# A change to a kernel

A Trainium2 kernel in Tile. Each change is traced through the code before it is run; then its result is given, and at the end why.

## The inputs

From the reference program:

~~~python
D_MODEL = 1024
BATCH = 1
SEQ = 256
DEPTH = 1
CHUNK = 64
CONV_DIM = D_MODEL
CONV_WIDTH = 31
GLA_HEADS = 4
GLA_DK = D_MODEL // 2
GLA_DV = D_MODEL
GLA_HK = GLA_DK // GLA_HEADS
GLA_HV = GLA_DV // GLA_HEADS
GATE_RANK = 16
GATE_TAU = 16.0
N_GROUPS = 8
EXPERTS_PER_GROUP = 8
N_EXPERTS = N_GROUPS * EXPERTS_PER_GROUP
TOP_K = 2
D_EXPERT = D_MODEL // 2
MOE_BLOCK = 128
LN_EPS = 1e-5
RMS_EPS = 1e-6
DEEPNORM_ALPHA = (2.0 * DEPTH) ** 0.25
DEEPNORM_BETA = (8.0 * DEPTH) ** -0.25
IN_SPLITS = (CONV_DIM, CONV_DIM, GLA_DK, GLA_DK, GLA_DV, GLA_DV, GATE_RANK, D_MODEL, D_MODEL)
D_IN_PROJ = sum(IN_SPLITS)
PLE_DIM = 256
EPS = 1e-6
LRU_WIDTH = 1024
LRU_BLOCKS = 8
LRU_BLOCK = LRU_WIDTH // LRU_BLOCKS
LRU_CONV = 4
LRU_C = 8.0
N_HEADS = 8
HEAD_DIM = 128
N_KV_HEADS = 2
GROUP = N_HEADS // N_KV_HEADS
ATTN_WIDTH = N_HEADS * HEAD_DIM
KV_WIDTH = N_KV_HEADS * HEAD_DIM
IDX_HEADS = 8
IDX_DIM = 64
TOPK_MAX = 256
Q_BLOCK = 128
N_BUCKETS = 32
MAX_DISTANCE = 128
D_FF = 3072
def setup_inputs(seed=0):
    out = dict(first_inputs(seed))
    for name, value in second_inputs(seed + 1).items():
        if name != "x":
            out[name + "_2"] = value
    return out
def setup_inputs(seed=0):
    import zlib
    import numpy as np
    out = dict(_drawn_inputs(seed))
    spreads = {}
    factors = {'b_in': 3.885,
     'conv_b': 3.681,
     'conv_ln_g': 2.86,
     'conv_ln_b': 5.34,
     'b_conv_out': 4.132,
     'b_gate_up': 3.554,
     'gla_norm_g': 3.708,
     'b_router_group': 6.873,
     'b_router_expert': 7.423,
     'lru_conv_b_2': 4.165,
     'lru_ba_2': 64.0,
     'lru_bx_2': 43.147,
     'q_norm_2': 8.0,
     'k_norm_2': 8.0,
     'ffn_conv_b_2': 8.0,
     'ple_norm_2': 7.568}
    for name, (base, spread) in spreads.items():
        noise = np.random.default_rng([zlib.crc32(name.encode()), seed]).standard_normal(out[name].shape)
        drawn = base * np.exp(spread * noise) if base else spread * noise
        out[name] = __import__('jax').numpy.asarray(drawn.astype(out[name].dtype))
    for name, factor in factors.items():
        out[name] = (out[name] * factor).astype(out[name].dtype)
    return out
~~~

## The kernel

This version passes the check below. Parts that the changes do not touch are left out, as marked.

~~~python
import math
from contextlib import ExitStack
import numpy as np
import concourse.bass as bass
import concourse.tile as tile
from concourse import mybir
F32 = mybir.dt.float32
F32R = mybir.dt.float32r
I32 = mybir.dt.int32
U32 = mybir.dt.uint32
AF = mybir.ActivationFunctionType
ALU = mybir.AluOpType
AX = mybir.AxisListType
PSUM = bass.MemoryType.PSUM
T = 256
D = 1024
P = 128
KC = D // P
NT = T // P
ALPHA = 2.0 ** 0.25
LN_EPS = 1e-5
RMS_EPS = 1e-6
CW = 31
N_EXP = 64
CAP = 32
N_BLK = 15
N_RING = (4, 9, 4)
def _wT(w):
    n = w.shape[1]
    return np.ascontiguousarray(w.reshape(8, P, n // 256, 256).transpose(2, 1, 0, 3)).reshape(-1, P, 2048)
def _wK(w):
    k, n = w.shape
    return np.ascontiguousarray(w.reshape(k // 512, 4, P, n // 512, 512).transpose(3, 0, 2, 1, 4)).reshape(-1, P, 2048)
def _pcol(v):
    v = np.asarray(v)
    lead = int(np.prod(v.shape[:-1])) if v.ndim > 1 else 1
    a = v.reshape(lead, -1, P)
    return a.transpose(2, 1, 0).reshape(P, -1)
VEC = {}
ROW = {}
CON = {}
def _pack(spec, parts):
    off = 0
    for name, n in parts:
        spec[name] = (off, n)
        off += n
    return off
NVEC = _pack(VEC, [
# ... lines 49 to 53 left out
NROW = _pack(ROW, [
    ("b_k", 512), ("b_v", 1024), ("b_out", 1024),
    ("ln1_g", 1024), ("ln1_b", 1024), ("ln2_g", 1024), ("ln2_b", 1024),
    ("mix_norm", 1024), ("ffn_norm", 1024), ("ple_norm", 1024),
])
NCON = _pack(CON, [("ident", 128), ("sl", 128), ("su", 128), ("cind", 2), ("iota", 64), ("causal", 128), ("buck", 384)])
# ... lines 60 to 66 left out
    def put(name, a):
        o, n = CON[name]
        c[:, o:o + n] = a
# ... lines 70 to 83 left out
def layout(inp):
# ... lines 85 to 90 left out
    def col(n):
        return w_in[:, OFF1[n][0]:OFF1[n][1]]
    def b1(n):
        return g["b_in"][0][OFF1[n][0]:OFF1[n][1]]
# ... lines 95 to 113 left out
    w2 = g["w_in_2"][0]
    lx, lg, qq, kk, vv, qi, ki, wi, ga, gb = np.split(w2, np.cumsum([1024, 1024, 1024, 256, 256, 512, 64, 8, 1024])[:9], axis=1)
    ga, lb = _wT(ga), _wT(g["w_lru_br_2"][0])
    parts = [_wT(lx), _wK(np.concatenate([kk, vv], 1)), _wT(qq), _wT(qi), _wT(lg),
             ga[0:2], lb[0:2], ga[2:4], lb[2:4], _wT(gb), _wT(g["w_attn_br_2"][0]), _wK(g["w_out_2"][0])]
    up = _wT(g["w_up_2"][0])
    for i in range(12):
# ... lines 121 to 141 left out
    out["vec"] = np.ascontiguousarray(np.concatenate([_pcol(vec[n]) for n in VEC], 1))
    row = {
        "b_k": b1("k"), "b_v": b1("v"), "b_out": g["b_out"][0],
        "ln1_g": g["ln1_g"][0], "ln1_b": g["ln1_b"][0],
        "ln2_g": g["ln2_g"][0], "ln2_b": g["ln2_b"][0],
        "mix_norm": g["mix_norm_2"][0], "ffn_norm": g["ffn_norm_2"][0], "ple_norm": g["ple_norm_2"][0],
    }
    out["row"] = np.ascontiguousarray(np.concatenate([row[n] for n in ROW])[None, :])
    out["con"] = consts()
    return out
class Builder:
    def __init__(self, tc, I, ctx, probe=None):
        self.tc, self.nc, self.I = tc, tc.nc, I
# ... lines 155 to 158 left out
        pool = lambda **k: ctx.enter_context(tc.tile_pool(**k))
        self.cpool = pool(name="cpool", bufs=1)
        self.ring = pool(name="ring", bufs=N_RING[0])
        self.small = pool(name="small", bufs=2)
        self.psum = pool(name="psum", bufs=8, space=PSUM)
        self.vec = self.cpool.tile([P, NVEC], F32, tag="vec", name="vec")
        self.con = self.cpool.tile([P, NCON], F32, tag="con", name="con")
        self.ones = self.cpool.tile([P, P], F32, tag="ones", name="ones")
        self.mhalf = self.cpool.tile([P, 8], F32, tag="mhalf", name="mhalf")
        self.x1 = self.cpool.tile([P, NT, D], F32, tag="x1", name="x1")
        self.acc = self.cpool.tile([P, NT, D], F32, tag="acc", name="acc")
        self.gain = self.cpool.tile([P, D], F32, tag="gain", name="gain")
        self.rb = self.cpool.tile([P, 8, T], F32, tag="rb", name="rb")
    def nm(self, s):
        self.n += 1
        return f"{s}_{self.n}"
    def t(self, pool, shape, tag, dt=F32, bufs=None):
        kw = {} if bufs is None else {"bufs": bufs}
        return pool.tile(shape, dt, tag=tag, name=self.nm(tag), **kw)
    def ps(self):
        return self.t(self.psum, [P, 512], "ps")
    def v(self, name, i=0, n=1):
        o, _ = VEC[name]
        return self.vec[:, o + i:o + i + n]
    def c(self, name):
        o, n = CON[name]
        return self.con[:, o:o + n]
    def row(self, pool, name, tag=None, n=None, bufs=None):
        o, w = ROW[name]
        t = self.t(pool, [P, w], tag or name, bufs=bufs)
        self.nc.sync.dma_start(t, self.I["row"][0:1, o:o + w].to_broadcast([P, w]))
        return t
    def spread_row(self, pool, name):
        nc = self.nc
        o, w = ROW[name]
        t = self.t(pool, [P, w], name)
        nc.scalar.dma_start(t[0:1, :], self.I["row"][0:1, o:o + w])
        for c in range(0, w, 512):
            ps = self.ps()
            nc.tensor.matmul(ps, self.ones[0:1, :], t[0:1, c:c + 512], start=True, stop=True)
            nc.scalar.copy(t[:, c:c + 512], ps)
        return t
    def load_gain(self, name):
        o, w = ROW[name]
        self.nc.sync.dma_start(self.gain, self.I["row"][0:1, o:o + w].to_broadcast([P, w]))
    def load(self, src, pool=None):
        w = self.t(pool or self.ring, [P, 2048], "w")
        self.nc.sync.dma_start(w, src)
        return w
    def next_w(self):
        self.wi += 1
        return self.load(self.W[self.wi - 1])
    def pump(self, n=None):
        if n is None:
            while self.fg or self.bg:
                (self.fg or self.bg).pop(0)()
            return
        if self.fg:
            self.fg.pop(0)()
        for _ in range(min(n, len(self.bg))):
            self.bg.pop(0)()
    def split(self, src, shape, pool, tag="hl"):
        nc = self.nc
        hi = self.t(pool, shape, tag + "h", F32R, bufs=3)
        lo = self.t(pool, shape, tag + "l", F32R, bufs=2)
        nc.scalar.copy(hi, src)
        nc.vector.tensor_tensor(lo, src, hi.bitcast(F32), ALU.subtract)
        self.pump(self.npump)
        return hi, lo
    def split_psum(self, hi, lo, ps):
        self.nc.scalar.copy(hi, ps)
        self.nc.vector.tensor_tensor(lo, ps, hi.bitcast(F32), ALU.subtract)
# ... lines 231 to 266 left out
    def rpow(self, out, src, scale, eps):
        n = out.shape[-1]
        t = self.t(self.small, [P, n], "rp")
        self.nc.vector.tensor_scalar(t, src, scale, eps, ALU.mult, ALU.add)
        self.nc.gpsimd.tensor_tensor(out, t, self.mhalf[:, :n], ALU.pow)
    def ln_stats(self, st, t, c, y):
        self.nc.vector.bn_stats(st[:, t, c, :], y)
    def layer_norm(self, st, t, y, out, g, b):
        nc = self.nc
        mv = self.t(self.small, [P, 2], "bmv")
        nc.vector.bn_aggr(mv, st[:, t].rearrange("p a b -> p (a b)"))
        rs = self.t(self.small, [P, 1], "brs")
        self.rpow(rs, mv[:, 1:2], 1.0, LN_EPS)
        for c in range(2):
            cs = slice(c * 512, (c + 1) * 512)
            nc.vector.scalar_tensor_tensor(out[:, cs], y[:, cs], mv[:, 0:1], g[:, cs], ALU.subtract, ALU.mult)
        for c in range(2):
            cs = slice(c * 512, (c + 1) * 512)
            nc.vector.scalar_tensor_tensor(out[:, cs], out[:, cs], rs, b[:, cs], ALU.mult, ALU.add)
    def setup(self):
        nc, I = self.nc, self.I
        cp = self.cpool
        self.wsm = self.t(cp, [P, KC, 88], "wsm")
        self.rel = self.t(cp, [32, 8], "rel")
        nc.scalar.dma_start(self.wsm, I["wsm"].rearrange("p (k c) -> p k c", k=KC))
        nc.scalar.dma_start(self.vec, I["vec"])
        nc.scalar.dma_start(self.con, I["con"])
        nc.scalar.dma_start(self.rel, I["rel"])
        nc.vector.memset(self.ones, 1.0)
        nc.vector.memset(self.mhalf, -0.5)
    def block1(self):
        nc, I, tc = self.nc, self.I, self.tc
        self.W, self.wi = I["w1"], 0
        ident = self.c("ident")
        with ExitStack() as es:
            self.hl = es.enter_context(tc.tile_pool(name="hl1", bufs=3, side="right"))
            late = es.enter_context(tc.tile_pool(name="late", bufs=2, side="right"))
            front = es.enter_context(ExitStack())
            s = front.enter_context(tc.tile_pool(name="s1", bufs=5))
            g4 = front.enter_context(tc.tile_pool(name="g4", bufs=1))
            def s8(shape, dt=F32):
                return self.t(s, shape, "s", dt)
            def q4(shape, dt=F32):
                return self.t(g4, shape, "q", dt, bufs=7)
            def e2(shape):
                return self.t(g4, shape, "e", bufs=2)
            self.nq = 7
            xt = self.t(self.ring, [P, 2048], "w")
            nc.sync.dma_start(xt, I["xT"])
            xtv = xt.rearrange("p (k t) -> p k t", k=KC)
# ... lines 317 to 337 left out
            def dec1():
                for t in range(NT):
                    ps = self.ps()
                    lps.append(ps)
                    nc.tensor.matmul(ps, fl[0:17, t * P:(t + 1) * P], gup[0:17, 0:512], start=True, stop=True)
                    nc.scalar.activation(ed[:, t, :], ps, AF.Abs)
                nc.scalar.activation(ed, ed, AF.Exp, scale=-1.0)
            def dec2():
                nc.scalar.activation(ed, ed, AF.Ln, bias=1.0)
                for t in range(NT):
                    nc.vector.scalar_tensor_tensor(la[:, t, :], lps[t], 0.0, ed[:, t, :], ALU.min, ALU.subtract)
                self.probe("la", la)
            def dec3():
                for t in range(NT):
                    ps = self.ps()
                    nc.tensor.matmul(ps, self.c("sl"), la[:, t, :], start=True, stop=True)
                    nc.scalar.activation(ed[:, t, :], ps, AF.Exp, scale=1.0 / 16.0)
            def dec4():
                ps = self.ps()
                psd = ps[:, 0:16].rearrange("p (h n) -> p h n", h=4)
                for h in range(4):
                    for t in range(NT):
                        nc.tensor.matmul(psd[:, h, 2 * t:2 * t + 2], la[:, t, h * P:(h + 1) * P], self.c("cind"), start=True, stop=True)
                nc.scalar.activation(dec, psd, AF.Exp, scale=1.0 / 16.0)
# ... lines 362 to 365 left out
            def conv(m):
                for j in reversed(range(CW)):
                    wj = self.vec[:, cw + m * CW + j:cw + m * CW + j + 1]
                    d = CW - 1 - j
                    a = acc[:, m, d:]
                    if d == 0:
                        self.bg.append(lambda a=a, wj=wj: nc.vector.tensor_scalar(
                            a, u[:, m, :], wj, self.v("conv_b", m), ALU.mult, ALU.add))
                    else:
                        self.bg.append(lambda a=a, wj=wj, d=d: nc.vector.scalar_tensor_tensor(
                            a, u[:, m, :T - d], wj, a, ALU.mult, ALU.add))
            pa = {}
            def ev_g(j, o):
                sg = e2([P, 2, T])
                for i in range(2):
                    m = 2 * j + i
                    nc.scalar.activation(sg[:, i, :], o[:, i, :], AF.Sigmoid, bias=self.v("b_g", m))
                    nc.vector.scalar_tensor_tensor(u[:, m, :], pa[j][:, i, :], self.v("b_a", m), sg[:, i, :], ALU.add, ALU.mult)
                    conv(m)
# ... lines 385 to 388 left out
            kt = q4([P, NT, 512])
            bk = self.row(g4, "b_k", "e", bufs=2)
            def ev_k(t, o):
                nc.vector.tensor_tensor(kt[:, t, :], o, bk, ALU.add)
                nc.vector.tensor_tensor(kt[:, t, :], kt[:, t, :], ed[:, t, :], ALU.mult)
            self.proj_tok(2, xh, xl, ev_k)
            qt = q4([P, 4, T])
            def ev_q(j, o):
                for i in range(2):
                    m = 2 * j + i
                    nc.scalar.activation(qt[:, m, :], o[:, i, :], AF.Identity, bias=bqs[:, m:m + 1], scale=128.0 ** -0.5)
            self.proj_T(2, xh, xl, ev_q)
            rT = s8([P, 8, T])
            def ev_r(j, o):
                for i in range(2):
                    m = 2 * j + i
                    nc.scalar.activation(rT[:, m, :], o[:, i, :], AF.Silu, bias=self.v("b_r", m))
                    nc.scalar.activation(rT[:, m, :], rT[:, m, :], AF.Copy, scale=self.v("gla_g", m))
            self.proj_T(4, xh, xl, ev_r)
            vt = self.x1
            bv = self.row(g4, "b_v", "q", bufs=7)
            for c in range(2):
                cs = slice(c * 512, (c + 1) * 512)
                self.proj_tok(2, xh, xl, lambda t, o: nc.vector.tensor_tensor(vt[:, t, cs], o, bv[:, cs], ALU.add))
            oh, ol = self.t(late, [P, 8, T], "m", F32R), self.t(late, [P, 8, T], "m", F32R)
            states, pso, rso = [], {}, {}
            def state(n):
# ... lines 416 to 447 left out
            def outT(t, hp):
                og = e2([P, 512])
                for i in range(2):
                    nc.scalar.activation(og[:, i * 256:(i + 1) * 256], pso[t, hp][:, i * 256:(i + 1) * 256], AF.Copy,
                                         scale=rso[t][:, 2 * hp + i:2 * hp + i + 1])
                ps = self.ps()
                for i in range(4):
                    nc.tensor.transpose(ps[:, i * P:(i + 1) * P], og[:, i * P:(i + 1) * P], ident)
                fs, ts = slice(4 * hp, 4 * hp + 4), slice(t * P, (t + 1) * P)
                y = e2([P, 4, P])
                nc.vector.tensor_tensor(y, ps.rearrange("p (i t) -> p i t", i=4), rT[:, fs, ts], ALU.mult)
                self.split_psum(oh[:, fs, ts], ol[:, fs, ts], y)
            self.fg += [lambda: state(0), lambda: state(1), lambda: outs(0), lambda: state(2), lambda: state(3), lambda: outs(1)]
            self.fg += [lambda t=t, hp=hp: outT(t, hp) for t in range(NT) for hp in range(2)]
            def gate(b0):
                sg = [q4([P, 4, T]) for _ in range(2)]
                def ev(j, o):
                    for k in range(2):
                        b = b0 + 2 * j + k
                        nc.scalar.activation(sg[j // 2][:, 2 * (j % 2) + k, :], o[:, k, :], AF.Tanh, bias=hb[:, b:b + 1], scale=0.5)
                self.proj_T(4, xh, xl, ev)
                return sg
# ... lines 470 to 473 left out
            self.pump()
            self.probe("conv", acc)
            zs = []
            self.conv_norm(acc, s8, g4, zs)
            m1 = s8([P, 8, T])
            self.proj_T(4, oh, ol, lambda j, o: nc.vector.scalar_tensor_tensor(
                m1[:, 2 * j:2 * j + 2, :], sgb[j // 2][:, 2 * (j % 2):2 * (j % 2) + 2, :], 1.0, o, ALU.add, ALU.mult))
            self.pump()
            zh, zl = zs
            mh, ml = self.t(late, [P, 8, T], "m", F32R), self.t(late, [P, 8, T], "m", F32R)
            def ev_c(j, o):
                sv = sga[j // 2][:, 2 * (j % 2):2 * (j % 2) + 2, :]
                js = slice(2 * j, 2 * j + 2)
                yc = e2([P, 2, T])
                for k in range(2):
                    nc.scalar.activation(yc[:, k, :], o[:, k, :], AF.Identity, bias=self.v("b_co", 2 * j + k))
                nc.vector.scalar_tensor_tensor(sv, sv, 1.0, yc, ALU.add, ALU.mult)
                nc.vector.tensor_tensor(m1[:, js, :], m1[:, js, :], sv, ALU.add)
                nc.scalar.copy(mh[:, js, :], m1[:, js, :])
                nc.vector.tensor_tensor(ml[:, js, :], m1[:, js, :], mh[:, js, :].bitcast(F32), ALU.subtract)
            self.proj_T(4, zh, zl, ev_c)
            self.probe("merged", m1)
            front.close()
            self.moe_ctx = ExitStack()
            self.ring2 = self.moe_ctx.enter_context(tc.tile_pool(name="ring2", bufs=N_RING[1]))
            self.load_gain("mix_norm")
            x1 = self.x1
            nc.sync.dma_start(x1, I["x"].rearrange("p (t d) -> p t d", t=NT))
            bo = self.row(late, "b_out", bufs=1)
            ln = self.rb.rearrange("p h (a b) -> p (h a) b", a=1).rearrange("p h b -> p (h b)")
            for i, n in enumerate(("ln1_g", "ln1_b")):
                o, w = ROW[n]
                nc.sync.dma_start(ln[:, i * D:(i + 1) * D], I["row"][0:1, o:o + w].to_broadcast([P, w]))
            for t in range(NT):
                nc.vector.scalar_tensor_tensor(x1[:, t, :], x1[:, t, :], ALPHA, bo, ALU.mult, ALU.add)
            st = self.t(self.small, [P, NT, 2, 6], "bst", bufs=1)
            def ev_o(c, t, o):
                xc = x1[:, t, c * 512:(c + 1) * 512]
                nc.vector.scalar_tensor_tensor(xc, o, 0.5, xc, ALU.mult, ALU.add)
                self.ln_stats(st, t, c, xc)
            for c in range(2):
                self.proj_tok(2, mh, ml, lambda t, o: ev_o(c, t, o))
            for t in range(NT):
                self.layer_norm(st, t, x1[:, t, :], x1[:, t, :], ln[:, 0:D], ln[:, D:2 * D])
            self.probe("x1", x1)
    def conv_norm(self, acc, s8, g4, zs):
        nc = self.nc
        bc = lambda v: v.rearrange("p (o t) -> p o t", o=1).to_broadcast([P, 4, T])
        mean, rstd = self.t(g4, [P, T], "mean"), self.t(g4, [P, T], "rstd")
        pv = []
        def n1():
            ps = self.ps()
            for m in range(8):
                nc.tensor.matmul(ps[:, :T], self.ones, acc[:, m, :], start=(m == 0), stop=(m == 7))
            nc.scalar.mul(mean, ps[:, :T], 1.0 / D)
            pv.append(self.ps())
        def n2(h):
            hs = slice(4 * h, 4 * h + 4)
            nc.vector.tensor_tensor(acc[:, hs, :], acc[:, hs, :], bc(mean), ALU.subtract)
            sq = self.t(g4, [P, 4, T], "q", bufs=self.nq)
            nc.scalar.activation(sq, acc[:, hs, :], AF.Square)
            for m in range(4):
                nc.tensor.matmul(pv[0][:, :T], self.ones, sq[:, m, :], start=(h == 0 and m == 0), stop=(h == 1 and m == 3))
        def n3():
            nc.vector.tensor_scalar(rstd, pv[0][:, :T], 1.0 / D, LN_EPS, ALU.mult, ALU.add)
            nc.scalar.activation(rstd, rstd, AF.Sqrt)
            nc.vector.reciprocal(rstd, rstd)
            zs.extend([s8([P, 8, T], F32R), s8([P, 8, T], F32R)])
        def n4(h):
            zh, zl = zs
            hs = slice(4 * h, 4 * h + 4)
            nc.vector.tensor_tensor(acc[:, hs, :], acc[:, hs, :], bc(rstd), ALU.mult)
            for m in range(4 * h, 4 * h + 4):
                nc.scalar.activation(acc[:, m, :], acc[:, m, :], AF.Silu, bias=self.v("cln_b", m), scale=self.v("cln_g", m))
            nc.scalar.copy(zh[:, hs, :], acc[:, hs, :])
            nc.vector.tensor_tensor(zl[:, hs, :], acc[:, hs, :], zh[:, hs, :].bitcast(F32), ALU.subtract)
        self.fg += [n1, lambda: n2(0), lambda: n2(1), n3, lambda: n4(0), lambda: n4(1)]
    def route(self, q):
        nc = self.nc
        ident = self.c("ident")
        x1T = self.acc.rearrange("p t (k c) -> p (t k) c", c=T)
        for t in range(NT):
            for b in range(2):
                ps = self.ps()
                for i in range(4):
                    f = 4 * b + i
                    nc.tensor.transpose(ps[:, i * P:(i + 1) * P], self.x1[:, t, f * P:(f + 1) * P], ident)
                eng = nc.vector.tensor_copy if t and b else nc.scalar.copy
                eng(x1T[:, 4 * b:4 * b + 4, t * P:(t + 1) * P], ps.rearrange("p (i t) -> p i t", i=4))
        ps = self.ps()
        for k in range(KC):
            nc.tensor.matmul(ps[:72, :T], self.wsm[:, k, 16:88], x1T[:, k, :], start=(k == 0), stop=(k == KC - 1))
        lgT = self.t(q, [72, T], "lgT")
        nc.scalar.activation(lgT, ps[:72, :T], AF.Identity, bias=self.v("b_rt")[0:72])
        ps = self.ps()
        for t in range(NT):
            nc.tensor.transpose(ps[:, t * 72:(t + 1) * 72], lgT[:, t * P:(t + 1) * P], ident[0:72, 0:72])
        lg = self.t(q, [P, NT, 72], "lg")
        nc.vector.tensor_copy(lg, ps[:, :NT * 72].rearrange("p (t c) -> p t c", t=NT))
        def sm(shape, tag):
            return self.t(q, shape, tag)
        B8 = [P, NT, 8]
        last = lambda a: a.rearrange("p (t o) -> p t o", o=1).to_broadcast(B8)
        io8 = self.c("iota")[:, 0:8].rearrange("p (o e) -> p o e", o=1).to_broadcast(B8)
        cand = sm(B8, "cand")
        im = sm([P, NT], "im")
        def first_max(src, tag):
            m, oh = sm([P, NT], tag + "m"), sm(B8, tag + "o")
            nc.vector.tensor_reduce(m, src, AX.X, ALU.max)
            nc.vector.tensor_tensor(cand, src, last(m), ALU.is_equal)
            nc.vector.scalar_tensor_tensor(cand, cand, -100.0, io8, ALU.mult, ALU.add)
            nc.vector.tensor_reduce(im, cand, AX.X, ALU.min)
            nc.vector.tensor_tensor(oh, cand, last(im), ALU.is_equal)
            return m, oh
        gl = lg[:, :, 0:8]
        gm, oh = first_max(gl, "g")
        tmp = sm([P, NT, 8, 8], "tmp")
        for t in range(NT):
            nc.vector.tensor_tensor(tmp[:, t], lg[:, t, 8:72].rearrange("p (g e) -> p e g", g=8),
                                    oh[:, t, :].rearrange("p (o g) -> p o g", o=1).to_broadcast([P, 8, 8]), ALU.mult)
        el = sm(B8, "el")
        nc.vector.tensor_reduce(el, tmp, AX.X, ALU.add)
        v1, e1 = first_max(el, "a")
        nc.vector.scalar_tensor_tensor(el, e1, -3.0e38, el, ALU.mult, ALU.add)
        v2, e2 = first_max(el, "b")
        ee = sm(B8, "ee")
        nc.vector.tensor_tensor(ee, e1, e2, ALU.add)
        ind = sm([P, NT, 64], "ind")
        def spread(out, e, t):
            nc.vector.tensor_tensor(out.rearrange("p (g e) -> p g e", g=8),
                                    oh[:, t, :].rearrange("p (g o) -> p g o", o=1).to_broadcast([P, 8, 8]),
                                    e[:, t, :].rearrange("p (o e) -> p o e", o=1).to_broadcast([P, 8, 8]), ALU.mult)
        for t in range(NT):
            spread(ind[:, t, :], ee, t)
        rk = self.rk
        ps = self.ps()
        nc.tensor.matmul(ps[:, 0:64], self.c("su"), ind[:, 0, :], start=True, stop=True)
        nc.tensor.matmul(ps[:, 64:128], self.c("su"), ind[:, 1, :], start=True, stop=False)
        nc.tensor.matmul(ps[:, 64:128], self.ones, ind[:, 0, :], start=False, stop=True)
        nc.vector.scalar_tensor_tensor(rk, ps[:, 0:128].rearrange("p (t e) -> p t e", t=NT), 1.0, ind, ALU.add, ALU.mult)
        nc.vector.tensor_scalar(rk, rk, -1.0, None, ALU.add)
        d, se, w1 = sm([P, NT], "d"), sm([P, NT], "se"), sm([P, NT], "w1")
        ex = sm(B8, "ex")
        nc.vector.tensor_tensor(ex, gl, last(gm), ALU.subtract)
        nc.scalar.activation(ex, ex, AF.Exp)
# ... lines 619 to 626 left out
        for t in range(NT):
            spread(self.wt[:, t, :], e1, t)
        ps = self.ps()
        nc.tensor.matmul(ps[:, :64], self.ones, ind[:, 0, :], start=True, stop=False)
        nc.tensor.matmul(ps[:, :64], self.ones, ind[:, 1, :], start=False, stop=True)
        cnt = sm([P, 64], "cnt")
        nc.vector.tensor_copy(cnt, ps[:, :64])
        self.probe("rk", rk)
        self.probe("wt", self.wt)
        return cnt
    def gather(self, G, xg, ne):
        nc = self.nc
        n = ne * CAP
        for k in range(KC):
            ps = self.ps()
            for t in range(NT):
                nc.tensor.matmul(ps[:, :n], self.x1[:, t, k * P:(k + 1) * P], G[:, t, :n], start=(t == 0), stop=(t == NT - 1))
            eng = nc.scalar.copy if k % 2 else nc.vector.tensor_copy
            eng(xg[:, k, :n], ps[:, :n])
    def expert(self, wts, xg, c0, ys, r0, q):
        nc = self.nc
        pa = self.ps()
        for k in range(KC):
            w = wts[k // 2][:, (k % 2) * 1024:(k % 2 + 1) * 1024]
            for j in range(4):
                nc.tensor.matmul(pa[j * 32:(j + 1) * 32, :256], xg[:, k, c0:c0 + CAP], w[:, j * 256:(j + 1) * 256],
                                 start=(k == 0), stop=(k == KC - 1), tile_position=(0, j * 32), skip_group_check=True)
        h = self.t(q, [64, 256], "h")
        nc.scalar.activation(h, pa[0:64, :256], AF.Silu)
        nc.vector.tensor_tensor(h, h, pa[64:128, :256], ALU.mult)
        pt = self.ps()
        for i in range(2):
            nc.tensor.transpose(pt[:, i * 64:(i + 1) * 64], h[:, i * P:(i + 1) * P], self.c("ident")[0:64, 0:64])
        hT = self.t(q, [P, 2, 2, CAP], "hT")
        nc.vector.tensor_copy(hT, pt[:, 0:128].rearrange("p (i a c) -> p i a c", i=2, a=2))
        py = self.ps()
        for k in range(4):
            w = wts[4 + k // 2][:, (k % 2) * 1024:(k % 2 + 1) * 1024]
            for j in range(4):
                nc.tensor.matmul(py[j * 32:(j + 1) * 32, :256], hT[:, k % 2, k // 2, :], w[:, j * 256:(j + 1) * 256],
                                 start=(k == 0), stop=(k == 3), tile_position=(0, j * 32), skip_group_check=True)
        for j in range(4):
            eng = nc.scalar.copy if j % 2 else nc.vector.tensor_copy
            eng(ys[r0:r0 + CAP, j * 256:(j + 1) * 256], py[j * 32:(j + 1) * 32, :256])
    def combine(self, WT, ys, rows=P, st=None):
        nc = self.nc
        for t in range(NT):
            for c in range(2):
                ps = self.ps()
                cs = slice(c * 512, (c + 1) * 512)
                nc.tensor.matmul(ps, WT[:rows, t * P:(t + 1) * P], ys[:rows, cs], start=True, stop=True)
                nc.vector.tensor_tensor(self.acc[:, t, cs], self.acc[:, t, cs], ps, ALU.add)
                if st is not None:
                    self.ln_stats(st, t, c, self.acc[:, t, cs])
    def moe(self):
        nc, tc = self.nc, self.tc
        wm = self.I["wm"]
        with ExitStack() as es:
            es.enter_context(self.moe_ctx)
            pool = lambda **k: es.enter_context(tc.tile_pool(side="right", **k))
            q = pool(name="mq", bufs=2)
            s = pool(name="ms", bufs=1)
            self.rk = self.t(s, [P, NT, 64], "rk", bufs=1)
            self.wt = self.t(s, [P, NT, 64], "wt", bufs=1)
            r3 = es.enter_context(ExitStack())
            ring3 = r3.enter_context(tc.tile_pool(name="ring3", bufs=N_RING[2], side="right"))
            with tc.tile_pool(name="mr", bufs=1, side="right") as mr:
                cnt = self.route(mr)
                rk, wt = self.rk, self.wt
                for t in range(NT):
                    nc.scalar.mul(self.acc[:, t, :], self.x1[:, t, :], ALPHA)
                tabs = self.moe_rest_tables(cnt, s)
            iota = self.c("iota")
            turn = [self.ring] * N_RING[0] + [self.ring2] * N_RING[1] + [ring3] * N_RING[2]
            def load(src, i):
                return self.load(src, turn[i % len(turn)])
            lg, lb = self.spread_row(s, "ln2_g"), self.spread_row(s, "ln2_b")
            nl = 0
            for g in range(16):
                gs = slice(g * 4, (g + 1) * 4)
                G = self.t(s, [P, NT, 4 * CAP], "G")
                W = self.t(s, [P, NT, 4 * CAP], "W")
                for t in range(NT):
                    Gv = G[:, t].rearrange("p (e c) -> p e c", c=CAP)
                    nc.vector.tensor_tensor(
                        Gv, iota[:, 0:CAP].rearrange("p (o c) -> p o c", o=1).to_broadcast([P, 4, CAP]),
                        rk[:, t, gs].rearrange("p (e o) -> p e o", o=1).to_broadcast([P, 4, CAP]), ALU.is_equal)
                    nc.vector.tensor_tensor(
                        W[:, t].rearrange("p (e c) -> p e c", c=CAP), Gv,
                        wt[:, t, gs].rearrange("p (e o) -> p e o", o=1).to_broadcast([P, 4, CAP]), ALU.mult)
                xg = self.t(s, [P, KC, 4 * CAP], "xg")
                self.gather(G, xg, 4)
                ps = self.ps()
                for t in range(NT):
                    nc.tensor.transpose(ps[:, t * P:(t + 1) * P], W[:, t, :], self.c("ident"))
                WT = self.t(s, [P, T], "WT")
                nc.scalar.copy(WT, ps[:, :T])
                ys = self.t(s, [P, D], "ys")
                for i in range(4):
                    e = 4 * g + i
                    wts = [load(wm[e, j], nl + j) for j in range(6)]
                    nl += 6
                    self.expert(wts, xg, i * CAP, ys, i * CAP, q)
                    if 5 * e < T:
                        self.early_bias(5 * e, min(5, T - 5 * e), self.rel)
                if g == 15:
                    self.moe_rest(tabs, rk, wt, s, q, load)
                    st = self.t(self.small, [P, NT, 2, 6], "bst", bufs=1)
                    self.combine(WT, ys, st=st)
                else:
                    self.combine(WT, ys)
            self.probe("ffn", self.acc)
            ss = self.t(self.small, [P, NT, 2], "rss")
            for t in range(NT):
                self.layer_norm(st, t, self.acc[:, t, :], self.x1[:, t, :], lg, lb)
                for c in range(2):
                    self.sq_half(ss, t, c)
            self.probe("x2", self.x1)
            r3.close()
            return ss
    def moe_rest_tables(self, cnt, s):
        nc = self.nc
        f = lambda tag: self.t(s, [P, 64], tag, bufs=1)
        nb, st, en, tmp = f("nb"), f("nbs"), f("nbe"), f("nbt")
        nc.vector.tensor_scalar(nb, cnt, float(CAP), None, ALU.is_gt)
        for m in range(2, T // CAP):
            nc.vector.tensor_scalar(tmp, cnt, float(CAP * m), None, ALU.is_gt)
            nc.vector.tensor_tensor(nb, nb, tmp, ALU.add)
        nc.vector.tensor_tensor_scan(en, self.ones[:, 0:64], nb, 0.0, ALU.mult, ALU.add)
        nc.vector.tensor_tensor(st, en, nb, ALU.subtract)
        tot = self.t(s, [P, 1], "ntot", I32, bufs=1)
        nc.vector.tensor_copy(tot, en[:, 63:64])
        jc = self.t(s, [P, 1], "jc", bufs=1)
        nc.vector.memset(jc, 0.0)
        return st, en, tot, jc
    def moe_rest(self, tabs, rk, wt, s, q, load):
        nc, tc = self.nc, self.tc
        st, en, tot, jc = tabs
        iota = self.c("iota")
        total = nc.values_load(tot[0:1, 0:1], min_val=0, max_val=N_BLK)
        with tc.For_i(0, total, 1):
            S = self.t(s, [P, 64], "rS", bufs=1)
            a = self.t(s, [P, 64], "ra", bufs=1)
            nc.vector.tensor_scalar(S, st, jc, None, ALU.is_le)
            nc.vector.tensor_scalar(a, en, jc, None, ALU.is_gt)
            nc.vector.tensor_tensor(S, S, a, ALU.mult)
            ef = self.t(s, [P, 2], "ref", bufs=1)
            ei = self.t(s, [P, 1], "rei", I32, bufs=1)
            nc.vector.tensor_tensor(a, S, iota, ALU.mult)
            nc.vector.tensor_reduce(ef[:, 0:1], a, AX.X, ALU.add)
            nc.vector.tensor_copy(ei, ef[:, 0:1])
            nc.vector.tensor_scalar(a, st, jc, -1.0, ALU.subtract, ALU.mult)
            nc.vector.scalar_tensor_tensor(a, a, 1.0, S, ALU.add, ALU.mult)
            nc.vector.tensor_reduce(ef[:, 1:2], a, AX.X, ALU.add)
            nc.vector.tensor_scalar(ef[:, 1:2], ef[:, 1:2], float(CAP), None, ALU.mult)
            G = self.t(s, [P, NT, CAP], "rG", bufs=1)
            Wr = self.t(s, [P, NT, CAP], "rW", bufs=1)
            rw = self.t(s, [P, NT, 2], "rrw", bufs=1)
            for t in range(NT):
                for i, src in enumerate((rk, wt)):
                    nc.vector.tensor_tensor(a, S, src[:, t, :], ALU.mult)
                    nc.vector.tensor_reduce(rw[:, t, i:i + 1], a, AX.X, ALU.add)
                nc.vector.tensor_tensor(rw[:, t, 0:1], rw[:, t, 0:1], ef[:, 1:2], ALU.subtract)
                nc.vector.tensor_scalar(G[:, t, :], iota[:, 0:CAP], rw[:, t, 0:1], None, ALU.is_equal)
                nc.vector.tensor_scalar(Wr[:, t, :], G[:, t, :], rw[:, t, 1:2], None, ALU.mult)
            nc.vector.tensor_scalar(jc, jc, 1.0, None, ALU.add)
            e = nc.sync.value_load(ei[0:1, 0:1], min_val=0, max_val=N_EXP - 1)
            wts = [load(self.I["wm"][bass.ds(e, 1), j].rearrange("o p c -> (o p) c"), j) for j in range(6)]
            xg = self.t(s, [P, KC, 4 * CAP], "xg")
            self.gather(G, xg, 1)
            ps = self.ps()
            for t in range(NT):
                nc.tensor.transpose(ps[0:CAP, t * P:(t + 1) * P], Wr[:, t, :], self.c("ident"))
            WT = self.t(s, [P, T], "rWT", bufs=1)
            nc.vector.tensor_copy(WT[0:CAP, :], ps[0:CAP, :T])
            ys = self.t(self.ring2, [P, 2048], "w")[:, 0:D]
            self.expert(wts, xg, 0, ys, 0, q)
            self.combine(WT, ys, CAP)
    def early_bias(self, j0, n, rel):
        nc = self.nc
        o, _ = CON["buck"]
        ps = self.ps()
        for i in range(n):
            j = j0 + i
            x = 127 - j if j < 128 else 127 + 128 - (j - 128)
            nc.tensor.matmul(ps[:, i * 8:(i + 1) * 8], self.con[0:32, o + x:o + x + P], rel, start=True, stop=True)
        nc.vector.tensor_copy(self.rb[:, :, j0:j0 + n], ps[:, :n * 8].rearrange("p (j h) -> p h j", h=8))
    def sq_half(self, ss, t, c):
        j = self.ps()
        self.nc.scalar.activation(j, self.x1[:, t, c * 512:(c + 1) * 512], AF.Square, scale=D ** -0.5, accum_out=ss[:, t, c:c + 1])
    def rms_T(self, ss, s8, q):
        nc = self.nc
# ... lines 819 to 824 left out
        for t in range(NT):
            xs = self.t(q, [P, D], "q", bufs=self.nq)
            for b in range(2):
                bs = slice(b * 512, (b + 1) * 512)
                nc.vector.scalar_tensor_tensor(xs[:, bs], self.x1[:, t, bs], rs[:, t:t + 1], self.gain[:, bs], ALU.mult, ALU.mult)
                ps = self.ps()
                for i in range(4):
# ... lines 832 to 853 left out
    def ple(self, c):
        nc = self.nc
        w = self.t(self.ring, [P, 2048], "w")
        nc.sync.dma_start(w[:, 0:1536], self.I["wpp"][c])
        pss = []
        for t in range(NT):
            pss.append(self.ps())
            for k in range(2):
                nc.tensor.matmul(pss[t], w[:, D + k * T + t * P:D + k * T + (t + 1) * P], w[:, k * 512:(k + 1) * 512],
                                 start=(k == 0), stop=(k == 1))
        return pss
    def block2(self, out, ss):
        nc, I, tc = self.nc, self.I, self.tc
        self.W, self.wi = I["w2"], 0
        x = self.x1
        ident = self.c("ident")
        def q4(shape, dt=F32):
            return self.t(qp, shape, "q", dt)
        with ExitStack() as es:
            self.hl = es.enter_context(tc.tile_pool(name="hl2", bufs=3))
            s = es.enter_context(tc.tile_pool(name="s2", bufs=6))
            inner = es.enter_context(ExitStack())
            qp = inner.enter_context(tc.tile_pool(name="q2", bufs=7))
            self.nq = 7
            def s8(shape, dt=F32):
                return self.t(s, shape, "s", dt)
            c8 = self.t(self.small, [P, 8], "c8", bufs=1)
            self.softplus_neg(c8, self.v("lam", 0, 8))
# ... lines 882 to 885 left out
            xh, xl = self.rms_T(ss, s8, qp)
            self.load_gain("ffn_norm")
            at = inner.enter_context(tc.tile_pool(name="at", bufs=1))
            bg = self.bg.append
# ... lines 890 to 893 left out
            def gates(m):
                ua, r, ii = lr[m // 4]
                i = m % 4
                ps = self.ps()
                nc.tensor.matmul(ps[:, 0:T], wab[:, m, :], ua[:, i, :], start=True, stop=True)
                nc.tensor.matmul(ps[:, T:2 * T], wab[:, 8 + m, :], ua[:, i, :], start=True, stop=True)
                nc.scalar.activation(r[:, i, :], ps[:, 0:T], AF.Sigmoid, bias=self.v("ba", m))
                nc.scalar.activation(ii[:, i, :], ps[:, T:2 * T], AF.Sigmoid, bias=self.v("bx", m))
            def tanhs(g):
                ua, r, ii = lr[g]
                nc.vector.tensor_tensor(ii, ii, ua, ALU.mult)
                for i in range(4):
                    nc.scalar.activation(ua[:, i, :], r[:, i, :], AF.Tanh, scale=c8[:, 4 * g + i:4 * g + i + 1])
            def exps(g):
                ua, r, ii = lr[g]
                for i in range(4):
                    nc.scalar.activation(r[:, i, :], r[:, i, :], AF.Exp, scale=nc8[:, 4 * g + i:4 * g + i + 1])
            def mults(g):
                th, a, ii = lr[g]
                mu = q4([P, 4, T])
                nc.vector.tensor_tensor(mu, a, a, ALU.mult)
                nc.vector.scalar_tensor_tensor(th, mu, 1.0, th, ALU.add, ALU.mult)
                nc.scalar.activation(th, th, AF.Sqrt)
                nc.vector.tensor_tensor(ii, th, ii, ALU.mult)
                for i in range(4):
                    nc.vector.tensor_tensor_scan(th[:, i, :], a[:, i, :], ii[:, i, :], 0.0, ALU.mult, ALU.add)
# ... lines 920 to 922 left out
                def ev_x(j, o):
                    for i in range(2):
                        m = 2 * j + i
                        a = ua[:, m % 4, :]
                        for k in (3, 2, 1, 0):
                            wk = self.vec[:, cw + 4 * m + k:cw + 4 * m + k + 1]
                            d = 3 - k
                            if d == 0:
                                nc.scalar.activation(a, o[:, i, :], AF.Identity, bias=self.v("lconv_b", m), scale=wk)
                            else:
                                nc.vector.scalar_tensor_tensor(a[:, d:], o[:, i, :T - d], wk, a[:, d:], ALU.mult, ALU.add)
# ... lines 934 to 945 left out
            def knorm():
                for t in range(NT):
                    ss = self.t(self.small, [P, 2], "kss")
                    rs = self.t(self.small, [P, 2], "krs")
                    for h in range(2):
                        e = self.t(at, [P, P], "ke")
                        nc.scalar.activation(e, kv[:, t, h * P:(h + 1) * P], AF.Square, accum_out=ss[:, h:h + 1])
                    self.rpow(rs, ss, 1.0 / P, RMS_EPS)
                    for h in range(2):
                        nc.vector.tensor_scalar(kv[:, t, h * P:(h + 1) * P], kv[:, t, h * P:(h + 1) * P], rs[:, h:h + 1], None, ALU.mult)
            def ktrans():
                psk = self.ps()
                for t in range(NT):
                    for h in range(2):
                        nc.tensor.transpose(psk[:, h * T + t * P:h * T + (t + 1) * P], kv[:, t, h * P:(h + 1) * P], ident)
                nc.scalar.mul(kT, psk.rearrange("p (h t) -> p h t", h=2), gk)
# ... lines 962 to 964 left out
            def ev_q(j, o):
                nc.vector.tensor_copy(qT[:, 2 * j:2 * j + 2, :], o)
                e = self.t(at, [P, 2, T], "qs", bufs=2)
                nc.scalar.activation(e, o, AF.Square)
                def sums():
                    for m in range(2):
                        for t in range(NT):
                            nc.tensor.matmul(pss[t][:, 2 * j + m:2 * j + m + 1], e[:, m, t * P:(t + 1) * P], self.ones[:, 0:1], start=True, stop=True)
                self.fg += [lambda: None, sums]
            self.proj_T(4, xh, xl, ev_q)
            rq = self.t(at, [P, NT, 8], "rq")
            def qnorm():
                for t in range(NT):
                    self.rpow(rq[:, t, :], pss[t][:, 0:8], 1.0 / P, RMS_EPS)
                nc.vector.tensor_scalar(rq, rq, 128.0 ** -0.5, None, ALU.mult)
# ... lines 980 to 1022 left out
            def top8(t, i):
                n, sc = (t + 1) * P, neg[t]
                m8 = self.t(self.small, [P, 8], "m8")
                nc.vector.max(m8, sc[:, :n])
                nc.vector.match_replace(sc[:, :n], m8, sc[:, :n], -3.4e38)
                if i == 7:
                    cd = sc[:, t * P:n]
                    nc.vector.tensor_scalar(sc[:, :n], sc[:, :n], -3.4e38, None, ALU.is_equal)
                    nc.vector.tensor_tensor(cd, cd, cz, ALU.mult)
                    nc.vector.tensor_scalar(sc[:, :n], sc[:, :n], 1.0, 1.0e30, ALU.subtract, ALU.mult)
# ... lines 1033 to 1036 left out
            def soft(t, h):
# ... lines 1038 to 1040 left out
                L = self.t(at, [P, T], "L", bufs=5)
# ... lines 1042 to 1054 left out
            def probT(t, h):
                L = Ls.pop((t, h))
                pt = self.ps()
                for b in range(t + 1):
                    nc.tensor.transpose(pt[:, b * P:(b + 1) * P], L[:, b * P:(b + 1) * P], ident)
                if t == 0:
                    nc.scalar.copy(PT0[:, h, :], pt[:, :P])
                else:
                    nc.scalar.copy(PT1[:, :, h, :], pt[:, :2 * P].rearrange("p (b t) -> p b t", b=2))
            LAG = 3
# ... lines 1065 to 1078 left out
            def ev_l(j, o):
                i = slice(2 * (j % 2), 2 * (j % 2) + 2)
                js = slice(2 * j, 2 * j + 2)
                gl = self.t(at, [P, 2, T], "qs", bufs=2)
                nc.scalar.activation(gl, o, AF.Gelu_apprx_tanh)
                nc.vector.tensor_tensor(gl, gl, lr[j // 2][0][:, i, :], ALU.mult)
                nc.scalar.copy(yh[:, js, :], gl)
                nc.vector.tensor_tensor(yl[:, js, :], gl, yh[:, js, :].bitcast(F32), ALU.subtract)
# ... lines 1087 to 1113 left out
            def ev_b(j, o):
                m = slice(2 * j, 2 * j + 2)
                sv = sgb[j // 2][:, 2 * (j % 2):2 * (j % 2) + 2, :]
                nc.vector.scalar_tensor_tensor(sv, sv, 1.0, o, ALU.add, ALU.mult)
                nc.vector.tensor_tensor(m1[:, m, :], m1[:, m, :], sv, ALU.add)
                nc.scalar.copy(mh[:, m, :], m1[:, m, :])
                nc.vector.tensor_tensor(ml[:, m, :], m1[:, m, :], mh[:, m, :].bitcast(F32), ALU.subtract)
# ... lines 1121 to 1123 left out
            def ev_o(c, t, o, f):
                xc = x[:, t, c * 512:(c + 1) * 512]
                nc.vector.scalar_tensor_tensor(xc, o, f, xc, ALU.mult, ALU.add)
                self.sq_half(ss, t, c)
# ... lines 1128 to 1131 left out
            qp = es.enter_context(tc.tile_pool(name="q3", bufs=4))
            sf = es.enter_context(tc.tile_pool(name="sf", bufs=2))
            self.nq = 4
            pp = self.acc
            def ple_norm(c):
                pss = self.ple(c)
                r = self.rms_T(ss, s8, qp)
                for t in range(NT):
                    nc.scalar.copy(pp[:, t, c * 512:(c + 1) * 512], pss[t])
                return r
# ... lines 1142 to 1151 left out
                def ev_fg(j, o):
                    for i in range(2):
                        m = 2 * j + i
                        a = gt[:, i, :]
                        for k in (2, 1, 0):
                            wk = self.vec[:, fw + 3 * m + k:fw + 3 * m + k + 1]
                            d = 2 - k
                            if d == 0:
                                nc.scalar.activation(a, o[:, i, :], AF.Identity, bias=self.v("fconv_b", m), scale=wk)
                            else:
                                nc.vector.scalar_tensor_tensor(a[:, d:], o[:, i, :T - d], wk, a[:, d:], ALU.mult, ALU.add)
                    nc.scalar.activation(gt, gt, AF.Gelu_apprx_tanh)
                def ev_fu(j, o):
                    js = slice(2 * (j % 4), 2 * (j % 4) + 2)
                    nc.vector.tensor_tensor(gt, gt, o, ALU.mult)
                    h, l = hh[j // 4][:, js, :], hl[j // 4][:, js, :]
                    nc.scalar.copy(h, gt)
                    nc.vector.tensor_tensor(l, gt, h.bitcast(F32), ALU.subtract)
# ... lines 1170 to 1172 left out
                def __init__(self, ts):
                    self.ts = ts
                def __getitem__(self, i):
                    return self.ts[i[1] // 8][:, i[1] % 8, i[2]]
# ... lines 1177 to 1183 left out
                def ev_p(t, o):
                    e = self.t(qp, [P, 512], "q", bufs=4)
                    nc.scalar.activation(e, o, AF.Sigmoid)
                    nc.vector.tensor_tensor(e, e, pp[:, t, cs], ALU.mult)
                    nc.vector.tensor_tensor(e, e, x[:, t, cs], ALU.add)
                    nc.sync.dma_start(out[t * P:(t + 1) * P, cs], e)
                self.proj_tok(2, xh, xl, ev_p)
def kernel(**inputs):
# ... lines 1192 to 1195 left out
    arrays, I = {}, {}
    for name, a in lay.items():
        arrays[f"in_{name}_dram"] = a
        I[name] = nc.dram_tensor(f"in_{name}_dram", a.shape, mybir.dt.from_np(a.dtype), kind="ExternalInput").ap()
    out = nc.dram_tensor("out_0_dram", (1, T, D), F32, kind="ExternalOutput").ap()
# ... lines 1201 to 1209 left out
~~~

## The check

Each version is built for the chip and then run in the instruction-level simulator with its race detector on. The run must end, and the outputs must be finite and agree with the reference within bounds. A version can fail by a data race, a semaphore race, a deadlock, NaN or inf, wrong values, a read of memory that it has not written, or a refusal by the build. The simulator fills memory that was never written with NaN and refuses most reads of bytes that still belong to an earlier tile. Tile gives a tile its slot at its first write; tiles of one tag take their slots in the order in which the code first writes them, while other ready work may be reordered; a deadlock over slots is found when the kernel is built. The race detector takes semaphore waits and drains, with what follows from them, as order. Queue order serves between TensorE's matmuls and transposes, except in the row-tile case below; on another engine it does not order a compute instruction's write after an earlier compute instruction's read, whatever the distance. It also counts as data races, when nothing orders them, two engines on one PSUM bank and 32-partition quadrant, reads included; two matmuls from different row tiles of one tiling mode into one bank and quadrant; and two Pool instructions in which different Q7 cores both read or both write the same 16 partitions, the cores being counted from each operand's start partition. A wait on an engine's compute instruction covers its earlier compute instructions. Most reads of SBUF or PSUM bytes last written under another tensor's name are refused, padding included.

## Change 1, to the kernel above

~~~diff
--- before.py
+++ after.py
@@ -24,7 +24,7 @@
 N_EXP = 64
 CAP = 32
 N_BLK = 15
-N_RING = (4, 9, 4)
+N_RING = (4, 10, 4)
 def _wT(w):
     n = w.shape[1]
     return np.ascontiguousarray(w.reshape(8, P, n // 256, 256).transpose(2, 1, 0, 3)).reshape(-1, P, 2048)
@@ -188,16 +188,14 @@
         t = self.t(pool, [P, w], tag or name, bufs=bufs)
         self.nc.sync.dma_start(t, self.I["row"][0:1, o:o + w].to_broadcast([P, w]))
         return t
-    def spread_row(self, pool, name):
+    def spread_row(self, t, name):
         nc = self.nc
         o, w = ROW[name]
-        t = self.t(pool, [P, w], name)
         nc.scalar.dma_start(t[0:1, :], self.I["row"][0:1, o:o + w])
         for c in range(0, w, 512):
             ps = self.ps()
             nc.tensor.matmul(ps, self.ones[0:1, :], t[0:1, c:c + 512], start=True, stop=True)
             nc.scalar.copy(t[:, c:c + 512], ps)
-        return t
     def load_gain(self, name):
         o, w = ROW[name]
         self.nc.sync.dma_start(self.gain, self.I["row"][0:1, o:o + w].to_broadcast([P, w]))
@@ -496,16 +494,16 @@
             front.close()
             self.moe_ctx = ExitStack()
             self.ring2 = self.moe_ctx.enter_context(tc.tile_pool(name="ring2", bufs=N_RING[1]))
-            self.load_gain("mix_norm")
             x1 = self.x1
             nc.sync.dma_start(x1, I["x"].rearrange("p (t d) -> p t d", t=NT))
-            bo = self.row(late, "b_out", bufs=1)
+            self.load_gain("b_out")
             ln = self.rb.rearrange("p h (a b) -> p (h a) b", a=1).rearrange("p h b -> p (h b)")
             for i, n in enumerate(("ln1_g", "ln1_b")):
                 o, w = ROW[n]
                 nc.sync.dma_start(ln[:, i * D:(i + 1) * D], I["row"][0:1, o:o + w].to_broadcast([P, w]))
             for t in range(NT):
-                nc.vector.scalar_tensor_tensor(x1[:, t, :], x1[:, t, :], ALPHA, bo, ALU.mult, ALU.add)
+                nc.vector.scalar_tensor_tensor(x1[:, t, :], x1[:, t, :], ALPHA, self.gain, ALU.mult, ALU.add)
+            self.load_gain("mix_norm")
             st = self.t(self.small, [P, NT, 2, 6], "bst", bufs=1)
             def ev_o(c, t, o):
                 xc = x1[:, t, c * 512:(c + 1) * 512]
@@ -551,6 +549,14 @@
     def route(self, q):
         nc = self.nc
         ident = self.c("ident")
+        room = [0]
+        def sm(shape, tag):
+            n = int(np.prod(shape[1:]))
+            room[0] += n
+            a = q[:, room[0] - n:room[0]]
+            for i, d in enumerate(shape[:1:-1]):
+                a = a.rearrange("p (x y) -> p x y", y=d) if i == 0 else a.rearrange("p (x z) y -> p x z y", z=d)
+            return a
         x1T = self.acc.rearrange("p t (k c) -> p (t k) c", c=T)
         for t in range(NT):
             for b in range(2):
@@ -563,15 +569,13 @@
         ps = self.ps()
         for k in range(KC):
             nc.tensor.matmul(ps[:72, :T], self.wsm[:, k, 16:88], x1T[:, k, :], start=(k == 0), stop=(k == KC - 1))
-        lgT = self.t(q, [72, T], "lgT")
+        lgT = sm([P, T], "lgT")[0:72, :]
         nc.scalar.activation(lgT, ps[:72, :T], AF.Identity, bias=self.v("b_rt")[0:72])
         ps = self.ps()
         for t in range(NT):
             nc.tensor.transpose(ps[:, t * 72:(t + 1) * 72], lgT[:, t * P:(t + 1) * P], ident[0:72, 0:72])
-        lg = self.t(q, [P, NT, 72], "lg")
+        lg = sm([P, NT, 72], "lg")
         nc.vector.tensor_copy(lg, ps[:, :NT * 72].rearrange("p (t c) -> p t c", t=NT))
-        def sm(shape, tag):
-            return self.t(q, shape, tag)
         B8 = [P, NT, 8]
         last = lambda a: a.rearrange("p (t o) -> p t o", o=1).to_broadcast(B8)
         io8 = self.c("iota")[:, 0:8].rearrange("p (o e) -> p o e", o=1).to_broadcast(B8)
@@ -690,17 +694,15 @@
             self.wt = self.t(s, [P, NT, 64], "wt", bufs=1)
             r3 = es.enter_context(ExitStack())
             ring3 = r3.enter_context(tc.tile_pool(name="ring3", bufs=N_RING[2], side="right"))
-            with tc.tile_pool(name="mr", bufs=1, side="right") as mr:
-                cnt = self.route(mr)
-                rk, wt = self.rk, self.wt
-                for t in range(NT):
-                    nc.scalar.mul(self.acc[:, t, :], self.x1[:, t, :], ALPHA)
-                tabs = self.moe_rest_tables(cnt, s)
+            cnt = self.route(self.t(s, [P, D], "ys"))
+            rk, wt = self.rk, self.wt
+            for t in range(NT):
+                nc.scalar.mul(self.acc[:, t, :], self.x1[:, t, :], ALPHA)
+            tabs = self.moe_rest_tables(cnt, s)
             iota = self.c("iota")
             turn = [self.ring] * N_RING[0] + [self.ring2] * N_RING[1] + [ring3] * N_RING[2]
             def load(src, i):
                 return self.load(src, turn[i % len(turn)])
-            lg, lb = self.spread_row(s, "ln2_g"), self.spread_row(s, "ln2_b")
             nl = 0
             for g in range(16):
                 gs = slice(g * 4, (g + 1) * 4)
@@ -730,6 +732,10 @@
                     if 5 * e < T:
                         self.early_bias(5 * e, min(5, T - 5 * e), self.rel)
                 if g == 15:
+                    lgb = self.t(ring3, [P, 2048], "w")
+                    lg, lb = lgb[:, 0:D], lgb[:, D:]
+                    self.spread_row(lg, "ln2_g")
+                    self.spread_row(lb, "ln2_b")
                     self.moe_rest(tabs, rk, wt, s, q, load)
                     st = self.t(self.small, [P, NT, 2, 6], "bst", bufs=1)
                     self.combine(WT, ys, st=st)
@@ -797,9 +803,9 @@
             ps = self.ps()
             for t in range(NT):
                 nc.tensor.transpose(ps[0:CAP, t * P:(t + 1) * P], Wr[:, t, :], self.c("ident"))
-            WT = self.t(s, [P, T], "rWT", bufs=1)
+            tail = self.t(self.ring2, [P, 2048], "w")
+            ys, WT = tail[:, 0:D], tail[:, D:D + T]
             nc.vector.tensor_copy(WT[0:CAP, :], ps[0:CAP, :T])
-            ys = self.t(self.ring2, [P, 2048], "w")[:, 0:D]
             self.expert(wts, xg, 0, ys, 0, q)
             self.combine(WT, ys, CAP)
     def early_bias(self, j0, n, rel):
~~~

### Trace

1. The hunks in order.
 - `N_RING`: ring2 grows from 9 to 10 slots of [128, 2048] fp32, 8 KiB per partition each.
 - `spread_row`: takes a destination AP instead of a pool, and returns nothing.
 - block1 tail: `b_out` goes into `self.gain`, not a `late` tile. `mix_norm` is loaded into `self.gain` after the two ALPHA instructions.
 - `route`: `sm` now carves column ranges out of one [128, 1024] tile. `lgT` and `lg` use it too.
 - `moe`: the pool `mr` goes. `route` gets a tile of tag `ys` in pool `s`. The early ln2 rows go.
 - `moe`, g == 15: one ring3 tile `lgb` holds ln2_g and ln2_b.
 - `moe_rest`: `WT` moves from tag `rWT` into columns 1024..1279 of the ring2 tile that holds `ys`.

2. Ring rotation. `turn` has 4 + 10 + 4 = 18 entries. With `nl = 0`, expert 0 takes four ring slots and two ring2 slots. Expert 1 (nl = 6) takes six ring2 slots. Expert 2 (nl = 12) takes indices 12, 13 in ring2 and 14..17 in ring3. Expert 3 starts at 18, index 0 again. The last expert has nl = 378 = 21·18, so it has the shape of expert 0. No expert needs more than six of ring2's ten slots, four of ring's four or four of ring3's four, so each one's six weights can be resident together.

3. `self.gain` as the b_out holder. The writer is `self.load_gain("b_out")`, with w = 1024, which fills [128, 1024]. The readers are the two `scalar_tensor_tensor(x1[:, t, :], x1[:, t, :], ALPHA, self.gain, ...)`. The shapes match, and both tensor inputs start at partition 0, so the two-input quadrant hazard does not arise.
 Could `self.load_gain("mix_norm")` overwrite the bytes too early? These two DMAs, both writes of `self.gain`, are not ordered by their queue, and a DMA is not ordered after VectorE by issue. Both accesses name the tile `gain`, so Tile records the write after the reads and gives the second DMA a wait on VectorE. VectorE itself waited for the first DMA, so the two DMAs follow each other by semaphores.

4. Can that wait on the SP queue close a cycle? The two VectorE instructions need the x load and the b_out load, both written earlier in the code, plus the release of the old `vt` contents of `x1`. The ring loads for `self.proj_tok(2, mh, ml, ...)` come after and are not needed by them. The cost is a later weight fetch only. The later `mix_norm` reader is `rms_T` (partly left out), called in block2, after this load.

5. Scratch size in `route`. Offsets in floats: lgT 0–255, lg to 400, cand 416, im 418, `gm`/`goh` 420 and 436, tmp 564, el 580, the `a` pair 598, the `b` pair 616, ee 632, ind 760, d/se/w1 766, ex 782, cnt 846. The tile has 1024, so 178 floats remain for the eight left-out lines 619–626; those cannot be judged further. No two ranges overlap, because `room[0]` only rises.

6. Are the views right? For [P, 2, 64], `shape[:1:-1]` is [64], and the first rearrange gives [P, 2, 64]. For [P, 2, 8, 8] it is [8, 8]: first [P, 16, 8], then `"p (x z) y -> p x z y"` with z = 8 gives [P, 2, 8, 8]. For [P, 2], [P, 64] and [P, 256] the list is empty and the plain slice stands. `[0:72, :]` then gives lgT 72 partitions starting at 0.
 Unwritten bytes: lgT's partitions 72..127 are never written, but the transposes read `lgT[:, t * P:(t + 1) * P]` on 72 partitions only. `lg` is written by one copy over all 144 columns, `tmp` by t = 0 and 1, `ind` by both `spread` calls, and `cnt` by its copy. Every printed read has its writer, under the same tile name.

7. Reuse of tag `ys`, with one slot. Is `cnt` still needed when group 0 writes its `ys`? The last printed reads of `cnt` are the `is_gt` lines of `moe_rest_tables`, called before the group loop. `st`, `en`, `tot` and `jc` are their own tiles, and `rk` and `wt` are too. Group 0's first `ys` write waits for the release of the route tile, whose accessors all precede it and need nothing from group 0. There is no cycle. `ys` in groups 0–15 is written in full before `combine`: four experts × 32 rows × 1024 columns.

8. `lgb` in ring3. It is requested at g == 15 after all four experts' loads, and ring3 has four slots. Its first write, `nc.scalar.dma_start(t[0:1, :], ...)`, waits for an older weight tile to be released; those tiles are used by experts already issued. Does anything later need ring3 while `lgb` is held? `moe_rest` calls `load(..., j)` with j = 0..5, hence `turn[0..5]`: four ring and two ring2 slots. `tail` is in ring2. So ring3 is not asked again, and `r3.close()` follows the layer norms that read `lg` and `lb`.

9. Inside `spread_row`, the DMA fills row 0 and the matmul uses `t[0:1, c:c + 512]` with K = 1, N = 512, one bank. The ScalarE copy then fills all 128 partitions from PSUM, including row 0. The copy depends on the matmul's PSUM result, so the matmul's read of row 0 is complete first. The second half's columns are disjoint. `lb = lgb[:, D:]` is 1024 wide, equal to w.

10. The dynamic loop. `tail` comes after two ring2 loads in each trip: three of ten slots. WT occupies columns 1024..1279 and ys 0..1023, so they are disjoint. `tensor_copy(WT[0:CAP, :], ...)` writes 32 rows, and `combine(WT, ys, CAP)` reads `WT[:32, ...]` and `ys[:32, ...]`. `expert` writes rows 0..31 over four 256-column pieces. Nothing reads rows 32 and up. `jc` is untouched by the diff. Tiles live across the loop (`lgb`, the outer `WT` and `ys`) have no competitor: inside, neither tag `ys` nor tag `WT` of pool `s` is requested.

11. Space in `moe`: ring2 +8 KiB; ln2 rows −8 KiB; rWT −1 KiB; `mr` gone. The sum falls.
 Space at the end of block1: ring2 +8 KiB and b_out −4 KiB, so +4 KiB. Bytes that can be added: ring 32768, ring2 81920, `m` 16384. In cpool: con 962 × 4 = 3848, ones 512, mhalf 32, x1, acc and rb 24576, gain 4096, wsm 2816, rel 32; together about 35936 with padding. If `split` is called with [128, 2048], hl1 is 5 × 8192 = 40960. That makes 207968 of about 212992, leaving about 5024 for `vec`, `small` and any unseen `late` tile. The spec of NVEC and the `split` calls are left out. The visible vector names (31 × 8 conv taps, 32, 72 and many 8s) suggest near 2 KiB for `vec`, and `small` looks under 2 KiB. It appears to fit, but the total cannot be fully formed.

12. Removal of `mr`: its close carried only a release of bytes to later pools, and no later pool in `moe` is opened over it. Its tiles' dependencies move to the `ys` tile.

13. Weighing. No ordering, slot or shape fault was found. The riskiest new access is the second write of `self.gain` behind the VectorE reads, closed by both using the one tile `gain`. Next is the `ys` scratch, closed by `tabs = self.moe_rest_tables(cnt, s)` standing before the loop. The remaining doubt is the block1 tail's space and the left-out lines of `route`. The forecast is that the version passes; a build refusal for space would be the first alternative.

Verdict before the run: it passes the check (chance of passing: 84 in 100).

### Result

The version passed the check.

## Why change 1 passed

A near version deadlocked:

~~~text
DeadlockException: Deadlock detected!
Tile w_1328_8893 (needed by I-8840, BassTileLoopBlock from kernel.py::773) is waiting for a slot of tag 'w' of pool 'ring' (bufs=4); only 1 of that tag's slots is held (by w_1316_8811), but this control-flow block can't start until as many are free as its body uses.
If the tiles on a line above must be live at the same time, raise bufs= for their tag or give some of them another tag.
  line 1207, in kernel: with tile.TileContext(nc) as tc, ExitStack() as ctx:
~~~

From that version to this one:

~~~diff
--- before.py
+++ after.py
@@ -25,5 +25,5 @@
 CAP = 32
 N_BLK = 15
-N_RING = (4, 10, 5)
+N_RING = (4, 10, 4)
 def _wT(w):
     n = w.shape[1]
@@ -733,5 +733,5 @@
                         self.early_bias(5 * e, min(5, T - 5 * e), self.rel)
                 if g == 15:
-                    lgb = self.t(self.ring, [P, 2048], "w")
+                    lgb = self.t(ring3, [P, 2048], "w")
                     lg, lb = lgb[:, 0:D], lgb[:, D:]
                     self.spread_row(lg, "ln2_g")
~~~

The easiest place to break is the new tile that lives across the dynamic loop. `lg` and `lb` are views of `lgb`, written before `self.moe_rest(...)` and read by `layer_norm` after it, so `lgb` keeps its slot during the whole loop. The line that keeps this right is `lgb = self.t(ring3, [P, 2048], "w")`.

The loop body calls `load(..., j)` for j = 0..5. With `turn` beginning with four `self.ring` entries, that takes four `ring` slots and two `ring2` slots, and `tail` takes a third of `ring2`'s ten. It asks `ring3` for nothing.

The near version had `self.t(self.ring, [P, 2048], "w")`. The message says the loop block waits on tag `'w'` of pool `'ring'` (bufs=4) with one slot held by `w_1316_8811`, and that the block "can't start until as many are free as its body uses". The body uses four, three were free, and the holder is `lgb`, released only after the loop: `nm` numbers the tiles in order, and from `lgb` to the loop's first load come four `ps` tiles in the two `spread_row` calls and seven tiles of `moe_rest`, which is the step from `w_1316` to `w_1328`. The rule comes from the message; the counts come from the code. The other printed hunk changes `ring3`'s size and the number of its entries at the end of `turn`, so it leaves the four `ring` slots and the body's use of them as they were. Tile found this at build, so no program reached a chip.

The trace in hindsight. Step 8 decided it: "`turn[0..5]`: four ring and two ring2 slots", with `tail` in `ring2`, hence "ring3 is not asked again". Recounted, that holds: 4 + 10 + 4 = 18 entries, and indices 0..3 are `ring`. Step 8 did not state that this loop block needs as many of `ring`'s slots free as its body uses before it starts; the near version's message supplies that.

The offsets of step 5 recount to 846 of 1024 and the sum of step 11 to 207968. Step 5 rested on unseen lines of `route`, step 11 on an unseen NVEC and `split` calls. The pass settles both doubts for the simulator and build: the scratch sufficed and the space fitted.

To carry over. When a tile that must outlive a dynamic Tile loop is moved into a rotating pool, count the slots of that tag that the loop body uses and check that, with the held tile, they fit in `bufs`; a pool the body never asks is safe from this deadlock.
